# A change to a kernel

A Trainium2 kernel in raw Bass. Each change is traced through the code before it is run; then its result is given, and at the end why.

## The inputs

From the reference program:

~~~python
D_MODEL = 1024
BATCH = 1
SEQ = 256
DEPTH = 2
N_A_LAYERS = DEPTH // 2
N_B_LAYERS = DEPTH - N_A_LAYERS
POOL_WINDOWS = (2, 4, 8, 16)
N_POOL_GROUPS = len(POOL_WINDOWS)
POOL_GROUP = D_MODEL // N_POOL_GROUPS
N_HEADS = 16
QK_NOPE_DIM = 128
QK_ROPE_DIM = 64
QK_DIM = QK_NOPE_DIM + QK_ROPE_DIM
V_DIM = 128
Q_LORA_RANK = 256
KV_LORA_RANK = 128
ROPE_THETA = 10000.0
Q_BLOCK = 128
D_FF = 2816
RMS_EPS = 1e-6
N_EVEN = (DEPTH + 1) // 2
N_ODD = DEPTH // 2
N_NORMS = 6
D_FF_2 = ((8 * D_MODEL // 3 + 127) // 128) * 128
FFN_RES = 0.5
SB_HEADS = 8
SB_HEAD_DIM = 64
SB_WIDTH = SB_HEADS * SB_HEAD_DIM
SB_BLOCK = 128
CONV_CH = D_MODEL // 2
CONV_WIDTH = 31
EVEN_IN = 3 * SB_WIDTH + 2 * CONV_CH
EVEN_OUT = SB_WIDTH + CONV_CH
GLA_HEADS = 4
GLA_KEY = D_MODEL // 2
GLA_VAL = D_MODEL
GLA_DK = GLA_KEY // GLA_HEADS
GLA_DV = GLA_VAL // GLA_HEADS
GATE_RANK = 16
GATE_TAU = 16.0
GLA_CHUNK = 64
ODD_IN = 2 * GLA_KEY + 2 * GLA_VAL + GATE_RANK
NORM_EPS = 1e-6
def setup_inputs(seed=0):
    out = dict(first_inputs(seed))
    for name, value in second_inputs(seed + 1).items():
        if name != "x":
            out[name + "_2"] = value
    return out
def setup_inputs(seed=0):
    import zlib
    import numpy as np
    out = dict(_drawn_inputs(seed))
    spreads = {}
    factors = {'ffn_pre_norm': 2.786,
     'ffn_post_norm': 3.488,
     'kv_in_norm': 7.073,
     'ckv_norm': 7.119,
     'q_lora_norm': 8.0,
     'conv_ln_b_2': 3.471,
     'gla_b_gate_2': 8.0}
    for name, (base, spread) in spreads.items():
        noise = np.random.default_rng([zlib.crc32(name.encode()), seed]).standard_normal(out[name].shape)
        drawn = base * np.exp(spread * noise) if base else spread * noise
        out[name] = __import__('jax').numpy.asarray(drawn.astype(out[name].dtype))
    for name, factor in factors.items():
        out[name] = (out[name] * factor).astype(out[name].dtype)
    return out
~~~

## The kernel

This version passes the check below. Parts that the changes do not touch are left out, as marked.

~~~python
import concourse.bass as bass
from concourse import mybir
from contextlib import ExitStack
P = 128
TOKENS, D, F = 256, 1024, 2816
TT = TOKENS // P
KD = D // P
NF = F // P
HEADS, ROPE, NOPE = 16, 64, 128
GROUP = 4
SB_PAIRS = 4
CONV_W, CONV_TILES = 31, 4
POOL_REACH = 2 * P
GLA_HEADS, GLA_DV = 4, 256
LEVELS = 7
EPS = 1e-6
QK_SCALE = float(NOPE + ROPE) ** -0.5
STAGES = (("ffn", 0), ("pool", 0), ("ffn", 1), ("kv", 0), ("ffn", 2), ("mla", 0), ("ffn", 3), ("final", 0),
          ("ffn", 4), ("hyb", 0), ("ffn", 5), ("ffn", 6), ("gla", 0), ("ffn", 7))
A_TILES = {"ffn": NF, "pool": 1, "kv": 2, "mla": 13, "final": 0, "hyb": 14, "gla": 16}
B_TILES = {"ffn": NF, "mla": 4, "gla": 1}
PRE_GAINS = ("ffn0", "pool", "ffn1", "kv", "ffn2", "mla", "ffn3", "ffn4", "hyb", "ffn5", "ffn6", "gla", "ffn7")
COL = {name: KD * i for i, name in enumerate(PRE_GAINS)}
_at = KD * len(PRE_GAINS)
for _name, _n in (("ones", KD), ("ckv", 1), ("q_lora", 2), ("ln_g", 4), ("ln_b", 4), ("conv_b", 4),
                  ("conv_w", 4 * CONV_W), ("bias_row", 1)):
    COL[_name] = _at
    _at += _n
# ... lines 29 to 35 stand in the diff
        reuse = bool(plan) and plan[-1]["kind"] == "kv"
        late = kind == "ffn" and not reuse
        s = dict(at, kind=kind, i=i, name=name, second=second, reuse=reuse, late=late)
        pre = 0 if reuse else 2
        mid = {"kv": 2, "mla": 2, "hyb": 2, "gla": 8}.get(kind, 0)
        s["norm_mid"] = at["norm"] + pre
        s["norm_post"] = s["norm_mid"] + mid
        s["square_mid"] = at["square"] + pre * (1 if late else 2)
        s["square_post"] = s["square_mid"] + mid
        plan.append(s)
        at["a"] += A_TILES[kind]
        at["b"] += B_TILES.get(kind, 0)
# ... lines 48 to 53 stand in the diff
        at["y"] += kind not in ("kv", "final")
        at["scaled"] += kind != "final" and not reuse and not late
        at["deferred"] += late
    return plan, at
def build(nc, wa, wb, x, cols_in, rows_in, ident_in, trig_in, pool_in, penal_in, sb_in, gla_in, gate_in,
          out, stages=STAGES):
    f32, f32r = mybir.dt.float32, mybir.dt.float32r
    ALU, ACT, AX = mybir.AluOpType, mybir.ActivationFunctionType, mybir.AxisListType
# ... lines 62 to 68 stand in the diff
            return ctx.enter_context(nc.sbuf_tensor(name, shape, dt))
        def sem(name):
            return ctx.enter_context(nc.semaphore(name))
        rawA = [sb(f"rawA{i}", [P, 2048]) for i in range(2)]
# ... lines 73 to 79 left out
        xh = sb("xh", [P, KD, TOKENS], f32r)
        xl = sb("xl", [P, KD, TOKENS], f32r)
        act_s = sb("act_s", [P, 2, TOKENS])
# ... lines 83 to 86 left out
        cols = sb("cols", [P, NCOL])
        ident = sb("ident", [P, P])
        ident_r = sb("ident_r", [P, P], f32r)
        mask_r = sb("mask_r", [P, P], f32r)
        ms = sb("ms", [P, NORMS, 2])
        ms_eps = sb("ms_eps", [P, NORMS])
        rstd = sb("rstd", [P, NORMS])
# ... lines 94 to 96 left out
        ckvh = sb("ckvh", [P, TOKENS], f32r)
        ckvl = sb("ckvl", [P, TOKENS], f32r)
# ... lines 99 to 101 left out
        oh2 = sb("oh2", [P, 8, TOKENS], f32r)
        ol2 = sb("ol2", [P, 8, TOKENS], f32r)
        arena = sb("arena", [P, 15384])
        X = ctx.enter_context(nc.psum_tensor("X", [P, 4, 512], f32))
        Y = ctx.enter_context(nc.psum_tensor("Y", [P, 4, 512], f32))
        def y_tile(t):
            return Y[:, 2 * t:2 * t + 2, :].rearrange("p a b -> p (a b)")
        def x_tile(t):
            return X[:, 2 * t:2 * t + 2, :].rearrange("p a b -> p (a b)")
# ... lines 111 to 116 stand in the diff
            return X[:, k // 2, (k % 2) * TOKENS:(k % 2 + 1) * TOKENS]
        class Region:
            def __init__(self):
                self.at = 0
            def take(self, *shape):
# ... lines 122 to 124 left out
                a = arena[:, self.at:self.at + n]
# ... lines 126 to 140 left out
        kv_s = rg.take(2, P)
        kv_rot = rg.take(2, TOKENS)
        trig = arena[:, 14872:15384].rearrange("p (a b) -> p a b", b=TOKENS)
# ... lines 144 to 197 left out
        a_loaded = [sem(f"a_loaded{i}") for i in range(2)]
        b_loaded = [sem(f"b_loaded{i}") for i in range(2)]
        a_hi, a_lo, a_free = sem("a_hi"), sem("a_lo"), sem("a_free")
        head_loaded, head_hi, head_lo = sem("head_loaded"), sem("head_hi"), sem("head_lo")
        b_hi, b_lo, b_free = sem("b_hi"), sem("b_lo"), sem("b_free")
        x_loaded, const_loaded = [sem("x_loaded0"), sem("x_loaded1")], sem("const_loaded")
        phase_loaded = {k: sem(f"{k}_loaded") for k in ("pool", "mla", "hyb", "gla")}
# ... lines 205 to 211 stand in the diff
        vec_chain = sem("vec_chain")
        gate_psum, up_psum, silu_done = sem("gate_psum"), sem("up_psum"), sem("silu_done")
        prod_done, prod_hi, prod_lo = sem("prod_done"), sem("prod_hi"), sem("prod_lo")
        out_done = sem("out_done")
        kv_psum, kvs_done, ckv_t, ckv_hi, ckv_lo = (sem(n) for n in ("kv_psum", "kvs_done", "ckv_t", "ckv_hi", "ckv_lo"))
        k_rope_done, m_set = sem("k_rope_done"), sem("m_set")
        cq_psum, cqs_done, cq_t, cq_hi, cq_lo = (sem(n) for n in ("cq_psum", "cqs_done", "cq_t", "cq_hi", "cq_lo"))
        mproj_psum, mproj_free = sem("mproj_psum"), [sem("mproj_free0"), sem("mproj_free1")]
        mscore_psum, mmax_done, mexp_done, mp_done = (sem(n) for n in ("mscore_psum", "mmax_done", "mexp_done", "mp_done"))
        mp_t, mpt_done, mo_psum, mo_hi, mo_lo = (sem(n) for n in ("mp_t", "mpt_done", "mo_psum", "mo_hi", "mo_lo"))
        sg_psum, ssig_done, sgated, conv_done = (sem(n) for n in ("sg_psum", "ssig_done", "sgated", "conv_done"))
        sqk_psum, sqk_done, sv_psum, sv_done = (sem(n) for n in ("sqk_psum", "sqk_done", "sv_psum", "sv_done"))
        sz_psum, s_chain, sln_done, ssp_done = (sem(n) for n in ("sz_psum", "s_chain", "sln_done", "ssp_done"))
        sr_psum, sw_done, so_psum = (sem(n) for n in ("sr_psum", "sw_done", "so_psum"))
        smean_psum, scen_done, ssq_done = (sem(n) for n in ("smean_psum", "scen_done", "ssq_done"))
        srstd_psum, sxn_done, scs_done = (sem(n) for n in ("srstd_psum", "sxn_done", "scs_done"))
        s_zeroed = sem("s_zeroed")
        cat_hi, cat_lo = sem("cat_hi"), sem("cat_lo")
        gqk_psum, gqk_done, glr_psum, glr_done = (sem(n) for n in ("gqk_psum", "gqk_done", "glr_psum", "glr_done"))
        ggate_psum, g_chain, gln_done, ggl_done = (sem(n) for n in ("ggate_psum", "g_chain", "gln_done", "ggl_done"))
        ge_psum, gexp_done, gx_done, gs_psum, gsum_done = (sem(n) for n in ("ge_psum", "gexp_done", "gx_done", "gs_psum", "gsum_done"))
        gcross_psum, gcross_done, gv_psum, gv_done = (sem(n) for n in ("gcross_psum", "gcross_done", "gv_psum", "gv_done"))
        gr_gained, level_done, ggl_hi, ggl_lo = sem("gr_gained"), sem("level_done"), sem("ggl_hi"), sem("ggl_lo")
# ... lines 235 to 254 left out
        def wait_y(engine, s, t, half=1):
            engine.wait_ge(y_part, 4 * s["y"] + 2 * t + half + 1)
        def wait_h(engine, s, t, half=1):
# ... lines 258 to 263 left out
        def _(sp):
# ... lines 265 to 305 left out
            for t in range(TT):
                sp.wait_ge(h_done, 4 * (total["update"] - 1) + 2 * t + 2)
# ... lines 308 to 310 left out
        def _(pool):
# ... lines 312 to 315 left out
            def load_row(r):
# ... lines 317 to 319 left out
                if r >= 2:
                    before = [s for s in plan if s["name"] == ROW_USERS[r - 2]][0]
                    pool.wait_ge(h_done, 4 * before["update"] + 4)
                pool.dma_start(row_gain[r % 2][:, :], rows_in[r:r + 1, :].partition_broadcast(P)
                               ).then_inc(row_loaded[r % 2], 16)
            pool.wait_ge(a_hi, 1)
            load_row(0)
# ... lines 327 to 348 stand in the diff
                while pending:
                    load_row(pending.pop())
                for k in before_mixer:
                    if k not in kinds:
                        continue
                    pool.wait_ge(h_done, 4 * s["update"])
                    if k == "mla":
                        pool.dma_start(trig, trig_in).then_inc(phase_loaded[k], 16)
                        pool.dma_start(mask_r[:, :], penal_in).then_inc(phase_loaded[k], 16)
                        nc.gpsimd.tensor_copy(ident_r[:, :], ident[:, :]).then_inc(m_set, 1)
# ... lines 359 to 368 left out
                                       ).then_inc(phase_loaded[k], 16)
                if s["kind"] == "gla":
                    for t in range(TT):
                        pool.wait_ge(gr_done, t + 1)
# ... lines 373 to 382 stand in the diff
                        pending.append(r + 2)
        @block.scalar
        def _(act):
            warmed = []
# ... lines 387 to 390 left out
            def split_A(n, p, part=None):
                if isinstance(n, int) and n >= NA:
                    return
                if part != 1 or isinstance(n, int) and n == 0:
                    act.wait_ge(a_loaded[p], loads(n, p))
                    act.wait_ge(a_free, n + 1)
                cut = slice(0, 2 * D) if part is None else slice(D * part, D * part + D)
                ins = nc.scalar.activation(hiA[p][:, cut], rawA[p][:, cut], ACT.Copy)
                if part != 0:
                    ins.then_inc(a_hi, 1)
            def split_B(n, p):
                act.wait_ge(b_loaded[p], loads(n, p))
                act.wait_ge(b_free, n + 1)
                nc.scalar.activation(hiB[p][:, :], rawB[p][:, :], ACT.Copy).then_inc(b_hi, 1)
            def mean_square(n, src, junk, scale, part=0):
                nc.scalar.activation(junk, src, ACT.Square, scale=scale,
                                     accum_out=ms[:, n, part:part + 1]).then_inc(ms_done, 1)
            def norm_in(s):
                if not s["reuse"]:
                    for t in range(TT):
                        for half in range(2):
                            wait_h(act, s, t, half)
# ... lines 413 to 422 stand in the diff
                    for half in range(2):
                        wait_y(act, s, t, half)
                        if t:
                            act.wait_ge(ms_done, s["square_post"] + half + 1)
                        junk = (act_s, act_h)[half].rearrange("p a b -> p (a b)")
                        mean_square(s["norm_post"] + t, Y[:, 2 * t + half, :], junk, D ** -0.5, half)
            def ffn(s):
                a, b, e = s["a"], s["b"], NF * s["ffn"]
                warm(ACT.Silu)
                if a == 0:
# ... lines 433 to 442 stand in the diff
                split_B(b, b % 2)
                def step(f, p, first=False, last=False):
                    if first:
                        split_A(a + 2, a % 2, 0)
                        if s["late"]:
                            act.wait_ge(root_psum, s["deferred"] + 1)
                            nc.scalar.activation(root, Y[:, 0, 0:TOKENS], ACT.Copy).then_inc(root_done, 1)
# ... lines 450 to 452 left out
                    if s["late"]:
                        act.wait_ge(gate_scaled, NF * s["deferred"] + 1 + f)
                        nc.scalar.activation(act_s[:, p, :], act_s[:, p, :], ACT.Silu).then_inc(silu_done, 1)
                    else:
                        act.wait_ge(gate_psum, e + 1 + f)
                        nc.scalar.activation(act_s[:, p, :], X[:, 2 * p, 0:TOKENS], ACT.Silu).then_inc(silu_done, 1)
                    act.wait_ge(prod_done, e + 1 + f)
                    nc.scalar.activation(act_hh[:, p, :], act_h[:, p, :], ACT.Copy).then_inc(prod_hi, 1)
# ... lines 461 to 468 left out
                step(NF - 1, 1, last=True)
                if s["second"]:
                    norm_out(s)
            def pooling(s):
                norm_in(s)
                xt_hi(s, "pool")
                split_A(s["a"] + 1, (s["a"] + 1) % 2)
            def latent(s):
# ... lines 477 to 489 stand in the diff
                xt_hi(s, "mla")
                split_A(a + 1, (a + 1) % 2)
                split_B(b, b % 2)
                def values(g):
                    for t in range(TT):
                        act.wait_ge(mproj_psum, 8 * g + 1 + t)
                        nc.scalar.activation(m_v[:, g % 2, t, :], X[:, t, :], ACT.Copy
# ... lines 497 to 501 left out
                for k in range(2):
                    act.wait_ge(cq_t, k + 1)
                    nc.scalar.activation(cqh[:, k, :], X[:, 2 + k, 0:TOKENS], ACT.Copy,
                                         scale=cols[:, COL["q_lora"] + k:COL["q_lora"] + k + 1]).then_inc(cq_hi, 1)
# ... lines 506 to 642 left out
            def gla(s):
# ... lines 644 to 661 left out
                for t in range(TT):
                    act.wait_ge(ggate_psum, t + 1)
                    sl = slice(512 * t, 512 * t + 512)
                    nc.scalar.activation(g_abs[:, sl], Y[:, 1 + t, :], ACT.Abs).then_inc(g_chain, 1)
                for t in range(TT):
                    sl = slice(512 * t, 512 * t + 512)
# ... lines 668 to 670 left out
                for t in range(TT):
                    sl = slice(512 * t, 512 * t + 512)
# ... lines 673 to 710 left out
                    mean_square(s["norm_mid"] + c, y_tile(t)[:, GLA_DV * i:GLA_DV * (i + 1)],
                                act_s[:, c % 2, :], GLA_DV ** -0.5)
# ... lines 713 to 740 left out
        def _(dve):
            chain = [0]
            def link(ins, now=True):
                chain[0] += 1
                ins.then_inc(vec_chain, 1)
                if now:
                    dve.wait_ge(vec_chain, chain[0])
            def split_A(n, p):
                if isinstance(n, int) and n >= NA:
                    return
                dve.wait_ge(a_hi, n + 1)
                nc.vector.tensor_tensor(loA[p][:, :], rawA[p][:, :], hiA[p][:, :].bitcast(f32),
                                        ALU.subtract).then_inc(a_lo, 1)
            def split_B(n, p):
                dve.wait_ge(b_hi, n + 1)
                nc.vector.tensor_tensor(loB[p][:, :], rawB[p][:, :], hiB[p][:, :].bitcast(f32),
                                        ALU.subtract).then_inc(b_lo, 1)
            def add_eps(n, square, halves=True):
                dve.wait_ge(ms_done, square)
                nc.vector.tensor_scalar(ms_eps[:, n:n + 1], ms[:, n, 0:1], ms[:, n, 1:2] if halves else EPS,
                                        EPS if halves else None, ALU.add, *([ALU.add] if halves else [])
                                        ).then_inc(eps_done, 1)
            def norm_in(s, dst=None, src=None):
                for t in range(TT):
                    add_eps(s["norm"] + t, s["square"] + 2 * t + 2)
                for t in range(TT):
                    n = s["norm"] + t
                    dve.wait_ge(rstd_done, n + 1)
                    nc.vector.tensor_scalar((dst or diag)(t), src(t) if src else ident[:, :], rstd[:, n:n + 1],
                                            None, ALU.mult).then_inc(diag_done, 1)
# ... lines 771 to 778 stand in the diff
                dve.wait_ge(row_loaded[r % 2], 16 * (r // 2 + 1))
                return row_gain[r % 2]
            def update(s, factor):
                if not s["second"]:
                    for t in range(TT):
                        for half in range(2):
                            cut = HALF[half]
                            wait_y(dve, s, t, half)
                            nc.vector.scalar_tensor_tensor(h[:, t, cut], Y[:, 2 * t + half, :], factor, h[:, t, cut],
                                                           ALU.mult, ALU.add).then_inc(h_done, 1)
                    return
                gain = wait_row(s)
                chain0 = chain[0]
                def weighted(t, half):
                    cut = HALF[half]
                    dve.wait_ge(ms_done, s["square_post"] + 2 * t + half + 1)
                    link(nc.vector.scalar_tensor_tensor(xs[:, t, cut], Y[:, 2 * t + half, :], factor, gain[:, cut],
                                                        ALU.mult, ALU.mult), now=False)
                def add(t, half):
                    cut, n = HALF[half], s["norm_post"] + t
                    dve.wait_ge(vec_chain, chain0 + 2 * t + half + 1)
                    dve.wait_ge(rstd_done, n + 1)
                    nc.vector.scalar_tensor_tensor(h[:, t, cut], xs[:, t, cut], rstd[:, n:n + 1], h[:, t, cut],
                                                   ALU.mult, ALU.add).then_inc(h_done, 1)
                weighted(0, 0)
                weighted(0, 1)
                add(0, 0)
                weighted(1, 0)
                add(0, 1)
                weighted(1, 1)
                add(1, 0)
                add(1, 1)
            def ffn(s):
                a, b, e = s["a"], s["b"], NF * s["ffn"]
                if a == 0:
# ... lines 814 to 825 stand in the diff
                def step(f, p, first=False, last=False):
                    split_B(b + f, (b + p) % 2)
                    up = X[:, 2 * p + 1, 0:TOKENS]
                    if s["late"]:
                        if first:
                            dve.wait_ge(root_done, s["deferred"] + 1)
                        dve.wait_ge(gate_psum, e + 1 + f)
                        nc.vector.tensor_tensor(act_s[:, p, :], X[:, 2 * p, 0:TOKENS], root, ALU.mult
                                                ).then_inc(gate_scaled, 1)
                        dve.wait_ge(up_psum, e + 1 + f)
                        nc.vector.tensor_tensor(act_h[:, p, :], up, root, ALU.mult).then_inc(up_scaled, 1)
                        dve.wait_ge(up_scaled, NF * s["deferred"] + 1 + f)
                        up = act_h[:, p, :]
                    dve.wait_ge(silu_done, e + 1 + f)
                    dve.wait_ge(up_psum, e + 1 + f)
# ... lines 841 to 843 left out
                    nc.vector.tensor_tensor(act_hl[:, p, :], act_h[:, p, :], act_hh[:, p, :].bitcast(f32),
                                            ALU.subtract).then_inc(prod_lo, 1)
# ... lines 846 to 855 left out
            def pooling(s):
# ... lines 857 to 860 left out
                gain = wait_row(s)
                for t in range(TT):
                    for half in range(2):
# ... lines 864 to 866 left out
                        nc.vector.tensor_tensor(h[:, t, cut], xs[:, t, cut], h[:, t, cut], ALU.add).then_inc(h_done, 1)
            def final(s):
                gain = wait_row(s)
                for t in range(TT):
                    n = s["norm"] + t
                    add_eps(n, s["square"] + 2 * t + 2)
                    dve.wait_ge(rstd_done, n + 1)
                    for half in range(2):
                        cut = HALF[half]
                        nc.vector.scalar_tensor_tensor(h[:, t, cut], h[:, t, cut], rstd[:, n:n + 1], gain[:, cut],
                                                       ALU.mult, ALU.mult).then_inc(h_done, 1)
            def rotate(out_ap, straight, swapped, tmp, done):
                chain[0] += 2
                nc.vector.tensor_tensor(tmp[:, 0, :], straight, trig[:, 0, :], ALU.mult).then_inc(vec_chain, 1)
                nc.vector.tensor_tensor(tmp[:, 1, :], swapped, trig[:, 1, :], ALU.mult).then_inc(vec_chain, 1)
                dve.wait_ge(vec_chain, chain[0])
                nc.vector.tensor_tensor(out_ap, tmp[:, 0, :], tmp[:, 1, :], ALU.add).then_inc(done, 1)
            def latent(s):
# ... lines 885 to 911 stand in the diff
                xt_lo(s, "mla")
                split_A(a + 1, (a + 1) % 2)
                split_B(b, b % 2)
                for t in range(TT):
                    n = s["norm_mid"] + t
                    add_eps(n, s["square_mid"] + t + 1, halves=False)
                    dve.wait_ge(rstd_done, n + 1)
                    nc.vector.tensor_scalar(cq_s[:, t, :], Y[:, 2 + t, 0:2 * P], rstd[:, n:n + 1], None, ALU.mult
# ... lines 920 to 1058 left out
            def gla(s):
# ... lines 1060 to 1080 left out
                        add_eps(s["norm_mid"] + c, s["square_mid"] + c + 1, halves=False)
                def head_out(lo, hi):
                    for c in range(lo, hi):
                        i, t = GLA_ORDER[c]
                        n = s["norm_mid"] + c
                        sl = slice(GLA_DV * i, GLA_DV * (i + 1))
# ... lines 1087 to 1130 left out
            for s in plan:
                {"ffn": ffn, "pool": pooling, "kv": latent, "mla": mla, "final": final, "hyb": hyb,
                 "gla": gla}[s["kind"]](s)
        @block.tensor
        def _(pe):
            owed = []
            def say(ins):
                if owed:
                    ins.then_inc(owed.pop(0), 1)
# ... lines 1140 to 1160 stand in the diff
                        wait_h(pe, s, t, 1)
                    if s["late"]:
                        if k == 0:
                            wait_h(pe, s, t, 0)
                        ins = nc.tensor.transpose(dst, src, ident[:, :])
                    else:
                        ins = nc.tensor.matmul(dst, src, diag(t), start=True, stop=True)
                    if k == 0:
                        say(ins)
                    if t == TT - 1:
                        ins.then_inc(xt_psum, 1)
            def wait_x(s, k=KD - 1):
                pe.wait_ge(xl_done, KD * s["xt"] + k + 1)
            def wait_A(n):
                pe.wait_ge(a_lo, n + 1)
            def column_block(n, j, width, out_ap):
                wh = bank_view(hiA[n % 2], width, KD, P)
                wl = bank_view(loA[n % 2], width, KD, P)
# ... lines 1179 to 1185 stand in the diff
                for j, dst in enumerate((out_ap, other_ap)):
                    if n or j:
                        wait_A(n)
                    wh, wl = bank_view(hiA[n % 2], 2, KD, P), bank_view(loA[n % 2], 2, KD, P)
# ... lines 1190 to 1198 stand in the diff
                wl = bank_view(loA[n % 2], rows, width)
                for t in range(TT):
                    for half in range(width // 512):
                        if t and half and last_half:
                            last_half()
                        for r in range(rows):
                            ah, al = act_of(k0 + r)
                            sl = slice(512 * half, 512 * half + 512)
                            ins = by_tokens(dst(t, half), ah[:, P * t:P * t + P], al[:, P * t:P * t + P],
# ... lines 1208 to 1210 left out
                    if t == 0 and between:
                        between()
# ... lines 1213 to 1215 left out
                    ins.then_inc(a_free, 1)
            def x_of(k):
                return xh[:, k, :], xl[:, k, :]
            def y_half(t, half):
# ... lines 1220 to 1226 stand in the diff
                    for k in range(KD):
# ... lines 1228 to 1234 stand in the diff
                        n = s["norm"] + t
                        pe.wait_ge(rstd_done, n + 1)
                        ins = mm(Y[:, 0, P * t:P * t + P], rstd[:, n:n + 1].broadcast_to([P, P]), ident[:, :],
                                 start=True, stop=True)
# ... lines 1239 to 1246 left out
                def down_half(p, t, half, first=False, last=False):
                    pb = (b + p) % 2
                    sl = slice(512 * half, 512 * half + 512)
                    return by_tokens(y_half(t, half), act_hh[:, p, P * t:P * t + P],
                                     act_hl[:, p, P * t:P * t + P], hiB[pb][:, sl], loB[pb][:, sl], first, last)
                def down(f, p, first=False):
                    pe.wait_ge(b_lo, b + 1 + f)
                    pe.wait_ge(prod_lo, e + 1 + f)
                    for t in range(TT):
# ... lines 1256 to 1264 stand in the diff
                    down(2 * j - 1, 1)
                    gate_up(2 * j + 1, 1)
                    down(2 * j, 0)
                gate_up(NF - 2, 0)
# ... lines 1269 to 1277 left out
                for half in range(2):
                    down_half(1, 0, half, last=True).then_inc(y_part, 1)
                down_half(0, 1, 1).then_inc(b_free, 1)
                for half in range(2):
                    down_half(1, 1, half, last=True).then_inc(y_part, 1)
                owed.append(b_free)
            def pooling(s):
                for k in range(KD):
                    if k == 0:
                        pe.wait_ge(diag_done, 2 * s["scaled"] + 2)
# ... lines 1288 to 1295 left out
                wh = bank_view(hiA[n % 2], 4, 2, 256)
                wl = bank_view(loA[n % 2], 4, 2, 256)
                for t in range(TT):
                    for g in range(4):
                        for r in range(2):
                            ah, al = x_of(2 * g + r)
# ... lines 1302 to 1307 left out
            def latent(s):
                transposes(s, 0)
                transposes(s, 1)
                for j in range(2):
                    n = s["a"] + j
                    wait_A(n)
                    wh = bank_view(hiA[n % 2], 4, 512)
                    wl = bank_view(loA[n % 2], 4, 512)
                    for t in range(TT):
                        for r in range(4):
                            k = 4 * j + r
# ... lines 1319 to 1343 stand in the diff
                transposes(s, 1)
                def bank(g, c):
                    if 4 * g + c // 2:
                        pe.wait_ge(mproj_free[c % 2], 4 * g + c // 2)
# ... lines 1348 to 1356 left out
                wh, wl = bank_view(hiA[a % 2], KD, 256), bank_view(loA[a % 2], KD, 256)
                for t in range(TT):
                    for k in range(KD):
                        if t == 0:
                            wait_x(s, k)
                        ah, al = x_of(k)
# ... lines 1363 to 1366 left out
                pe.wait_ge(k_rope_done, 2)
# ... lines 1368 to 1406 left out
                def scores(i):
# ... lines 1408 to 1414 left out
                    for t in range(TT):
                        keys = P * (t + 1)
                        dst = X[:, 2 + i % 2, P * t:P * t + keys]
# ... lines 1418 to 1430 left out
                def weigh(i):
# ... lines 1432 to 1437 left out
                    dst = Y[:, 2 + i % 2, 0:TOKENS]
# ... lines 1439 to 1457 left out
            def hyb(s):
# ... lines 1459 to 1468 left out
                def values(n, j, between=None):
                    wait_A(n)
                    wh, wl = bank_view(hiA[n % 2], 4, 512), bank_view(loA[n % 2], 4, 512)
                    for t in range(TT):
                        for r in range(4):
                            ah, al = x_of(4 * j + r)
# ... lines 1475 to 1507 left out
                def weigh(i):
# ... lines 1509 to 1512 left out
                    dst = Y[r, 2 + p % 2, 0:TOKENS]
# ... lines 1514 to 1557 left out
                for j in range(4):
# ... lines 1559 to 1562 left out
                    row_tile(a + 10 + j, 2 * j, 2, D, x_of, y_half, j == 0, j == 3, marks=j == 3,
                             between=(last_pairs, means, None, None)[j])
                    if j == 1:
                        variances()
            def gla(s):
# ... lines 1568 to 1579 left out
                wh, wl = bank_view(hiB[b % 2], KD, P), bank_view(loB[b % 2], KD, P)
# ... lines 1581 to 1591 left out
                def value_tile(n, j, mark):
                    wait_A(n)
                    wh, wl = bank_view(hiA[n % 2], 2, D), bank_view(loA[n % 2], 2, D)
                    for t in range(TT):
                        for half in range(2):
                            for r in range(2):
                                ah, al = x_of(2 * j + r)
                                sl = slice(512 * half, 512 * half + 512)
# ... lines 1600 to 1616 left out
                def head_products(c):
                    i, t = GLA_ORDER[c]
                    sl = slice(GLA_DV * i, GLA_DV * (i + 1))
# ... lines 1620 to 1686 left out
def shape_constants():
    import numpy as np
    i = np.arange(P)
    ident = np.eye(P, dtype=np.float32)
# ... lines 1691 to 1694 left out
    trig = np.stack([np.concatenate([c, c, c, c]), np.concatenate([-s, s, -s, s])], 1).astype(np.float32)
# ... lines 1696 to 1703 left out
    before = (i[:, None] < i[None, :]).astype(np.float32)
# ... lines 1705 to 1721 left out
def lay_out(w):
# ... lines 1723 to 1736 left out
    for kind, i in STAGES:
# ... lines 1738 to 1788 left out
    cols = np.concatenate([col(v) for v in pre] + [np.ones((P, KD), np.float32), col(w["ckv_norm"]),
# ... lines 1790 to 1795 left out
    ident, trig, pool, causal, sbc, gla = shape_constants()
    return dict(wa=wa, wb=wb, x=w["x"].reshape(TT, P, D), cols=cols, rows=rows, ident=ident, trig=trig, pool=pool,
                causal=causal, sb=sbc, gla=gla, gate=gate)
# ... lines 1799 to 1811 left out
~~~

## The check

Each version is built for the chip and then run in the instruction-level simulator with its race detector on. The run must end, and the outputs must be finite and agree with the reference within bounds. A version can fail by a data race, a semaphore race, a deadlock, NaN or inf, wrong values, a read of memory that it has not written, or a refusal by the build. The simulator fills memory that was never written with NaN and refuses most reads of bytes that still belong to an earlier tile.

## Change 1, to the kernel above

~~~diff
--- before.py
+++ after.py
@@ -29,7 +29,7 @@
 NCOL = _at
 ROW_USERS = ("pool", "final", "ffn4", "hyb", "ffn5", "ffn6", "gla", "ffn7")
 def stage_plan(stages):
-    plan, at = [], dict(a=0, b=0, update=0, norm=0, square=0, xt=0, ffn=0, row=0, y=0, scaled=0, deferred=0)
+    plan, at = [], dict(a=0, b=0, update=0, norm=0, square=0, xt=0, ffn=0, row=0, y=0, scaled=0, deferred=0, turned=0)
     for kind, i in stages:
         name = kind + str(i) if kind == "ffn" else kind
         second = kind in ("hyb", "gla") or (kind == "ffn" and i >= 4)
@@ -48,6 +48,7 @@
         at["norm"] += pre + mid + (2 if second else 0)
         at["square"] = s["square_post"] + (4 if second else 0)
         at["xt"] += kind != "final"
+        at["turned"] += kind != "final" and not reuse
         at["ffn"] += kind == "ffn"
         at["row"] += name in ROW_USERS
         at["update"] += kind != "kv"
@@ -62,7 +63,6 @@
     plan, total = stage_plan(stages)
     NA, NB, NORMS = total["a"], total["b"], total["norm"]
     kinds = [s["kind"] for s in plan]
-    KV_SCALED = plan[kinds.index("kv")]["scaled"]
     ctx = ExitStack()
     with ctx:
         def sb(name, shape, dt=f32):
@@ -111,6 +111,10 @@
         def x_slot(k):
             bank = (X[:, 0, :], Y[:, 0, :], X[:, 1, :], Y[:, 1, :], X[:, 2, :], X[:, 3, :], X[:, 2, :], X[:, 3, :])[k]
             return bank[:, TOKENS * (k // 6):TOKENS * (k // 6 + 1)]
+        def tokens_h(s):
+            return oh2 if s["reuse"] else xh
+        def tokens_l(s):
+            return ol2 if s["reuse"] else xl
         def diag(t):
             return xs[:, t, 0:P]
         def x_pair(k):
@@ -205,7 +209,7 @@
         row_loaded = [sem("row_loaded0"), sem("row_loaded1")]
         half_set = sem("half_set")
         ms_done, eps_done, rstd_done = sem("ms_done"), sem("eps_done"), sem("rstd_done")
-        post_eps = sem("post_eps")
+        sum_eps = sem("sum_eps")
         diag_done, xt_psum, xh_done, xl_done = sem("diag_done"), sem("xt_psum"), sem("xh_done"), sem("xl_done")
         y_part, h_done = sem("y_part"), sem("h_done")
         root_psum, root_done, gate_scaled, up_scaled = (sem(n) for n in ("root_psum", "root_done", "gate_scaled", "up_scaled"))
@@ -327,22 +331,28 @@
             if "pool" in kinds:
                 pool.dma_start(pool_c, pool_in).then_inc(phase_loaded["pool"], 16)
             load_row(1)
-            pending, eps_taken, post_taken = [], [0], [0]
+            pending, eps_taken, sums_taken = [], [0], [0]
             for s in plan:
                 def power(n):
                     nc.gpsimd.tensor_tensor(rstd[:, n:n + 1], ms_eps[:, n:n + 1], minus_half[:, :],
                                             ALU.pow).then_inc(rstd_done, 1)
+                def whole_power(n, square):
+                    sums_taken[0] += 1
+                    pool.wait_ge(ms_done, square)
+                    nc.gpsimd.tensor_scalar(ms_eps[:, n:n + 1], ms[:, n, 0:1], EPS, None, ALU.add).then_inc(sum_eps, 1)
+                    pool.wait_ge(sum_eps, sums_taken[0])
+                    power(n)
                 def powers(lo, hi):
                     for n in range(lo, hi):
                         eps_taken[0] += 1
                         pool.wait_ge(eps_done, eps_taken[0])
                         power(n)
-                def post_power(n, square):
-                    post_taken[0] += 1
+                def sum_power(n, square):
+                    sums_taken[0] += 1
                     pool.wait_ge(ms_done, square)
                     nc.gpsimd.tensor_scalar(ms_eps[:, n:n + 1], ms[:, n, 0:1], ms[:, n, 1:2], EPS, ALU.add, ALU.add
-                                            ).then_inc(post_eps, 1)
-                    pool.wait_ge(post_eps, post_taken[0])
+                                            ).then_inc(sum_eps, 1)
+                    pool.wait_ge(sum_eps, sums_taken[0])
                     power(n)
                 before_mixer = {"ffn1": ("mla",), "final": ("hyb",), "ffn5": ("gla",)}.get(s["name"], ())
                 powers(s["norm"], s["norm_mid"])
@@ -373,10 +383,14 @@
                         r4 = g_r[:, t, :].rearrange("p (a b) -> p a b", b=GLA_DV)
                         nc.gpsimd.tensor_tensor(r4, r4, g_ng.unsqueeze(1).broadcast_to([P, GLA_HEADS, GLA_DV]),
                                                 ALU.mult).then_inc(gr_gained, 1)
-                powers(s["norm_mid"], s["norm_post"])
+                if s["kind"] == "kv":
+                    for t in range(TT):
+                        whole_power(s["norm_mid"] + t, s["square_mid"] + t + 1)
+                else:
+                    powers(s["norm_mid"], s["norm_post"])
                 if s["second"]:
                     for t in range(TT):
-                        post_power(s["norm_post"] + t, s["square_post"] + 2 * t + 2)
+                        sum_power(s["norm_post"] + t, s["square_post"] + 2 * t + 2)
                 if s["name"] in ROW_USERS:
                     r = ROW_USERS.index(s["name"])
                     if r + 2 < len(ROW_USERS):
@@ -413,10 +427,14 @@
                             mean_square(s["norm"] + t, h[:, t, HALF[half]], Y[:, 2 * t + half, :], D ** -0.5, half)
             def xt_hi(s, gain):
                 for k in range(KD):
-                    act.wait_ge(xt_psum, KD * s["xt"] + (k + 1 if k < 4 else KD))
+                    if s["reuse"]:
+                        if k == 0:
+                            act.wait_ge(xl_done, KD * s["xt"])
+                    else:
+                        act.wait_ge(xt_psum, KD * s["turned"] + (k + 1 if k < 4 else KD))
                     if k >= 6:
                         act.wait_ge(xl_done, KD * s["xt"] + k - 1)
-                    nc.scalar.activation(xh[:, k, :], x_slot(k), ACT.Copy,
+                    nc.scalar.activation(tokens_h(s)[:, k, :], x_slot(k), ACT.Copy,
                                          scale=cols[:, COL[gain] + k:COL[gain] + k + 1]).then_inc(xh_done, 1)
             def norm_out(s):
                 for t in range(TT):
@@ -433,10 +451,15 @@
                     act.wait_ge(head_loaded, 16)
                     act.wait_ge(a_free, 1)
                     nc.scalar.activation(hiA[0][:, 0:D], rawA[0][:, 0:D], ACT.Copy).then_inc(head_hi, 1)
-                xt_hi(s, s["name"])
+                if s["reuse"]:
+                    latent_squares(plan[plan.index(s) - 1])
+                else:
+                    xt_hi(s, s["name"])
                 if a == 0:
                     split_A(0, 0, 1)
                 split_A(a + 1, (a + 1) % 2)
+                if s["reuse"]:
+                    latent_hi()
                 if s["late"]:
                     for t in range(TT):
                         mean_square(s["norm"] + t, h[:, t, :], xs[:, t, :], D ** -0.5)
@@ -477,13 +500,16 @@
                 norm_in(s)
                 xt_hi(s, "kv")
                 split_A(s["a"] + 1, (s["a"] + 1) % 2)
+                xt_hi(plan[plan.index(s) + 1], "ffn2")
+                split_A(s["a"] + 2, (s["a"] + 2) % 2)
+            def latent_squares(s):
                 for t in range(TT):
                     act.wait_ge(kv_psum, t + 1)
-                    mean_square(s["norm_mid"] + t, Y[:, 2 + t, 0:P], X[:, t, 0:P], P ** -0.5)
+                    mean_square(s["norm_mid"] + t, Y[:, 2, P * t:P * t + P], act_s[:, t, 0:P], P ** -0.5)
+            def latent_hi():
                 act.wait_ge(ckv_t, 1)
-                nc.scalar.activation(ckvh[:, :], X[:, 2, 0:TOKENS], ACT.Copy,
+                nc.scalar.activation(ckvh[:, :], Y[:, 0, 0:TOKENS], ACT.Copy,
                                      scale=cols[:, COL["ckv"]:COL["ckv"] + 1]).then_inc(ckv_hi, 1)
-                split_A(s["a"] + 2, (s["a"] + 2) % 2)
             def mla(s):
                 a, b = s["a"], s["b"]
                 norm_in(s)
@@ -771,8 +797,9 @@
             def xt_lo(s, gain):
                 for k in range(KD):
                     dve.wait_ge(xh_done, KD * s["xt"] + k + 1)
-                    nc.vector.scalar_tensor_tensor(xl[:, k, :], x_slot(k), cols[:, COL[gain] + k:COL[gain] + k + 1],
-                                                   xh[:, k, :].bitcast(f32), ALU.mult, ALU.subtract
+                    nc.vector.scalar_tensor_tensor(tokens_l(s)[:, k, :], x_slot(k),
+                                                   cols[:, COL[gain] + k:COL[gain] + k + 1],
+                                                   tokens_h(s)[:, k, :].bitcast(f32), ALU.mult, ALU.subtract
                                                    ).then_inc(xl_done, 1)
             def wait_row(s):
                 r = ROW_USERS.index(s["name"])
@@ -814,12 +841,17 @@
                     dve.wait_ge(head_hi, 1)
                     nc.vector.tensor_tensor(loA[0][:, 0:D], rawA[0][:, 0:D], hiA[0][:, 0:D].bitcast(f32), ALU.subtract
                                             ).then_inc(head_lo, 1)
-                xt_lo(s, s["name"])
+                if s["reuse"]:
+                    latent_tail(plan[plan.index(s) - 1])
+                else:
+                    xt_lo(s, s["name"])
                 if a == 0:
                     dve.wait_ge(a_hi, 1)
                     nc.vector.tensor_tensor(loA[0][:, D:2 * D], rawA[0][:, D:2 * D],
                                             hiA[0][:, D:2 * D].bitcast(f32), ALU.subtract).then_inc(a_lo, 1)
                 split_A(a + 1, (a + 1) % 2)
+                if s["reuse"]:
+                    latent_lo()
                 if s["late"]:
                     for t in range(TT):
                         add_eps(s["norm"] + t, s["square"] + t + 1, halves=False)
@@ -885,27 +917,29 @@
                 norm_in(s)
                 xt_lo(s, "kv")
                 split_A(s["a"] + 1, (s["a"] + 1) % 2)
-                for t in range(TT):
-                    n = s["norm_mid"] + t
-                    add_eps(n, s["square_mid"] + t + 1, halves=False)
-                    dve.wait_ge(rstd_done, n + 1)
-                    nc.vector.tensor_scalar(kv_s[:, t, :], Y[:, 2 + t, 0:P], rstd[:, n:n + 1], None, ALU.mult
-                                            ).then_inc(kvs_done, 1)
+                xt_lo(plan[plan.index(s) + 1], "ffn2")
+                split_A(s["a"] + 2, (s["a"] + 2) % 2)
+            def latent_tail(s):
                 dve.wait_ge(phase_loaded["mla"], 32)
                 dve.wait_ge(kv_psum, 3)
                 chain[0] += 2
-                nc.vector.tensor_tensor(kv_rot[:, 0, :], Y[:, 0, 0:TOKENS], trig[:, 0, :], ALU.mult).then_inc(vec_chain, 1)
-                nc.vector.tensor_tensor(kv_rot[:, 1, :], Y[:, 1, 0:TOKENS], trig[:, 1, :], ALU.mult).then_inc(vec_chain, 1)
+                nc.vector.tensor_tensor(kv_rot[:, 0, :], Y[:, 3, 0:TOKENS], trig[:, 0, :], ALU.mult).then_inc(vec_chain, 1)
+                nc.vector.tensor_tensor(kv_rot[:, 1, :], Y[:, 3, TOKENS:512], trig[:, 1, :], ALU.mult).then_inc(vec_chain, 1)
+                for t in range(TT):
+                    n = s["norm_mid"] + t
+                    dve.wait_ge(rstd_done, n + 1)
+                    nc.vector.tensor_scalar(kv_s[:, t, :], Y[:, 2, P * t:P * t + P], rstd[:, n:n + 1], None, ALU.mult
+                                            ).then_inc(kvs_done, 1)
                 dve.wait_ge(vec_chain, chain[0])
                 dve.wait_ge(m_set, 2)
                 for r in range(2):
                     rows = slice(64 * r, 64 * r + 64)
                     nc.vector.tensor_tensor(k_rope[rows, r, :], kv_rot[rows, 0, :], kv_rot[rows, 1, :], ALU.add
                                             ).then_inc(k_rope_done, 1)
+            def latent_lo():
                 dve.wait_ge(ckv_hi, 1)
-                nc.vector.scalar_tensor_tensor(ckvl[:, :], X[:, 2, 0:TOKENS], cols[:, COL["ckv"]:COL["ckv"] + 1],
+                nc.vector.scalar_tensor_tensor(ckvl[:, :], Y[:, 0, 0:TOKENS], cols[:, COL["ckv"]:COL["ckv"] + 1],
                                                ckvh[:, :].bitcast(f32), ALU.mult, ALU.subtract).then_inc(ckv_lo, 1)
-                split_A(s["a"] + 2, (s["a"] + 2) % 2)
             def mla(s):
                 a, b = s["a"], s["b"]
                 norm_in(s)
@@ -1140,21 +1174,17 @@
                 return ins
             def mm(*args, **kw):
                 return say(nc.tensor.matmul(*args, **kw))
-            def by_weights(out_ap, wh, wl, k, first, last):
-                mm(out_ap, wh, xh[:, k, :], start=first, stop=False)
-                mm(out_ap, wh, xl[:, k, :], start=False, stop=False)
-                return mm(out_ap, wl, xh[:, k, :], start=False, stop=last)
+            def by_weights(out_ap, wh, wl, k, first, last, th=xh, tl=xl):
+                mm(out_ap, wh, th[:, k, :], start=first, stop=False)
+                mm(out_ap, wh, tl[:, k, :], start=False, stop=False)
+                return mm(out_ap, wl, th[:, k, :], start=False, stop=last)
             def by_tokens(out_ap, ah, al, wh, wl, first, last):
                 mm(out_ap, ah, wh, start=first, stop=False)
                 mm(out_ap, ah, wl, start=False, stop=False)
                 return mm(out_ap, al, wh, start=False, stop=last)
             def transposes(s, t):
-                if s["reuse"] and t == 0:
-                    pe.wait_ge(ckv_lo, 1)
-                    pe.wait_ge(k_rope_done, 2)
-                first = KV_SCALED if s["reuse"] else s["scaled"]
                 if not s["late"]:
-                    pe.wait_ge(diag_done, 2 * first + t + 1)
+                    pe.wait_ge(diag_done, 2 * s["scaled"] + t + 1)
                 for k in range(KD):
                     dst, src = x_slot(k)[:, P * t:P * t + P], h[:, t, P * k:P * k + P]
                     if k == 3 and s["late"]:
@@ -1179,7 +1209,7 @@
                 for k in range(KD):
                     ins = by_weights(out_ap, wh[:, j, k, :], wl[:, j, k, :], k, k == 0, k == KD - 1)
                 return ins
-            def first_block(s, out_ap, other_ap, done, other_done):
+            def first_block(s, out_ap, other_ap, done, other_done, between=None):
                 n = s["a"]
                 if n == 0:
                     pe.wait_ge(head_lo, 1)
@@ -1190,9 +1220,12 @@
                     for k in range(KD):
                         if j == 0:
                             wait_x(s, k)
-                        ins = by_weights(dst, wh[:, j, k, :], wl[:, j, k, :], k, k == 0, k == KD - 1)
+                        ins = by_weights(dst, wh[:, j, k, :], wl[:, j, k, :], k, k == 0, k == KD - 1,
+                                         tokens_h(s), tokens_l(s))
                     if j or done:
                         ins.then_inc(other_done if j else done, 1)
+                    if j == 0 and between:
+                        between()
                 owed.append(a_free)
             def row_tile(n, k0, rows, width, act_of, dst, first, last, marks=False, between=None, last_half=None):
                 wh = bank_view(hiA[n % 2], rows, width)
@@ -1220,7 +1253,14 @@
                 return Y[:, 2 * t + half, :]
             def ffn(s):
                 a, b, e = s["a"], s["b"], NF * s["ffn"]
-                transposes(s, 0)
+                def latent_turned():
+                    for t in range(TT):
+                        pe.wait_ge(kvs_done, t + 1)
+                        ins = nc.tensor.transpose(Y[:, 0, P * t:P * t + P], kv_s[:, t, :], ident[:, :])
+                    ins.then_inc(ckv_t, 1)
+                if not s["reuse"]:
+                    transposes(s, 0)
+                    transposes(s, 1)
                 def block_of(f, p, j, between=None):
                     pa = (a + p) % 2
                     wh, wl = bank_view(hiA[pa], 2, KD, P), bank_view(loA[pa], 2, KD, P)
@@ -1228,7 +1268,7 @@
                         if k == 5 and between:
                             between()
                         ins = by_weights(X[:, 2 * p + j, 0:TOKENS], wh[:, j, k, :], wl[:, j, k, :], k,
-                                         k == 0, k == KD - 1)
+                                         k == 0, k == KD - 1, tokens_h(s), tokens_l(s))
                     ins.then_inc((gate_psum, up_psum)[j], 1)
                 def roots():
                     for t in range(TT):
@@ -1256,9 +1296,12 @@
                         for half in range(2):
                             ins = down_half(p, t, half, first)
                     ins.then_inc(b_free, 1)
-                transposes(s, 1)
-                first_block(s, X[:, 0, 0:TOKENS], X[:, 1, 0:TOKENS], gate_psum, up_psum)
+                first_block(s, X[:, 0, 0:TOKENS], X[:, 1, 0:TOKENS], gate_psum, up_psum,
+                            latent_turned if s["reuse"] else None)
                 gate_up(1, 1, fresh=True)
+                if s["reuse"]:
+                    pe.wait_ge(ckv_lo, 1)
+                    pe.wait_ge(k_rope_done, 2)
                 down(0, 0, first=True)
                 with pe.Fori(1, NF // 2 - 1) as j:
                     gate_up(2 * j, 0)
@@ -1319,25 +1362,19 @@
                             if t == 0:
                                 wait_x(s, k)
                             ah, al = x_of(k)
-                            ins = by_tokens(Y[:, 2 + t, 0:P], ah[:, P * t:P * t + P], al[:, P * t:P * t + P],
-                                            wh[:, r, 0:P], wl[:, r, 0:P], k == 0, k == KD - 1)
+                            ins = by_tokens(Y[:, 2, P * t:P * t + P], ah[:, P * t:P * t + P], al[:, P * t:P * t + P],
+                                            wh[:, r, 0:P], wl[:, r, 0:P], k == 0 and t == 0, k == KD - 1 and t == 1)
                         if j == 1:
                             ins.then_inc(kv_psum, 1)
                     for q in range(2):
                         for r in range(4):
                             k = 4 * j + r
                             sl = slice(P + P * q, 2 * P + P * q)
-                            ins = by_weights(Y[:, q, 0:TOKENS], wh[:, r, sl], wl[:, r, sl], k,
-                                             k == 0, k == KD - 1)
+                            ins = by_weights(Y[:, 3, TOKENS * q:TOKENS * q + TOKENS], wh[:, r, sl], wl[:, r, sl], k,
+                                             k == 0 and q == 0, k == KD - 1 and q == 1)
                     if j == 1:
                         ins.then_inc(kv_psum, 1)
                     owed.append(a_free)
-                for t in range(TT):
-                    pe.wait_ge(kvs_done, t + 1)
-                    ins = nc.tensor.transpose(X[:, 2, P * t:P * t + P], kv_s[:, t, :], ident[:, :])
-                    if t == 0:
-                        say(ins)
-                ins.then_inc(ckv_t, 1)
             def mla(s):
                 a, b = s["a"], s["b"]
                 transposes(s, 0)
~~~

### Trace

1. The hunks, in order.
   - `turned` counts stages that really transpose. `KV_SCALED` is dropped. `tokens_h/l` choose `oh2/ol2` for the reuse stage, which is ffn2.
   - Semaphore `post_eps` becomes `sum_eps`. Pool gains `whole_power` for the kv norm.
   - `xt_hi`/`xt_lo` write the chosen pair. ACT and DVE run them for ffn2 inside `latent`.
   - Latent squares, the `ckvh`/`ckvl` split and `k_rope` move into ffn2. The junk goes to `act_s`, and the turned latent goes to Y bank 0.
   - PE: the kv products move from Y banks 2 and 3 (one per t) into Y bank 2, columns 0:128 and 128:256. The rope products move from Y banks 0 and 1 into Y bank 3, columns 0:256 and 256:512. ffn2 skips its transposes and turns the latent between the gate and up blocks.

2. Transpose counts. PE raises `xt_psum` 8 times per stage that calls `transposes`. ffn2 no longer calls it, and `turned` skips reuse and final. For kv, ACT waits `KD*turned + k+1` for k < 4 and `KD*turned + KD` from k = 4 on; for the following mla, `turned` has grown by one only. `xh_done` and `xl_done` still count ffn2, matching `xt`. The counts agree.

3. Does the second `xt_hi` meet other users of its banks? The slots are X0, Y0, X1, Y1, X2, X3, X2, X3. During kv, PE writes only Y2 and Y3. At k=0, ACT waits `xl_done >= KD*xt`, so DVE has finished all kv slots. At k=6 it waits for `KD*xt+5`, so DVE has read slot 4 of X2. At k=7, slot 5 of X3 is done. These reads stay apart by bank. That k>=6 wait separates two readers of disjoint columns and is needed only because they share a bank.

4. First block of ffn2. `wait_x(s, 0)` needs slot 0 read by DVE, and the gate writes X0, whose only slot is 0. By k=7 all slots are read, so the up block in X1, `gate_up(1)` in X2/X3 and the turned latent in Y0 follow every slot read. `oh2`/`ol2` are written before they are read, because `xl_done` follows both writes.

5. Accumulation bits. In j=0, the t=0, k=0 product of Y2 carries `start`. It clears the bank, and t=1 then writes columns 128:256 with clear bits, so it overwrites. Its first matmul comes after that start and no second start appears; the j=1 products add. Y3 does the same over q. The Trainium skill's PSUM page allows one clearing matmul with disjoint columns. Values are right.

6. Deadlock. ACT in kv: `split_A(a+2)` waits `a_free >= a+3`. The existing pattern maps this to tile a being released, by the first matmul of j=1, which needs only tile a+1. In ffn2, PE's first matmul releases kv's second tile, so `split_A` of ffn2's a+1 can run. ACT's squares precede it. Pool's `whole_power` waits `square_mid+1`, then +2, and DVE scales `kv_s`. PE then turns both halves and raises `ckv_t`, ACT splits `ckvh`, DVE `ckvl`, and PE passes `ckv_lo` before `down`. No cycle appears.

7. Pool eps. `eps_taken` no longer counts kv's middle norms, and DVE no longer raises `eps_done` for them. `sum_eps` has one counter and one producer, with a wait after each increment. `ms[:, n, 0:1]` is written by ACT before `ms_done`. All are SBUF operands, legal on Pool.

8. Reuse of Y. Before `down(0, 0, first=True)` PE waits `ckv_lo` and `k_rope_done >= 2`. Y0's readers end with `ckvl`, Y3's with `vec_chain` before `k_rope`. Y2's DVE reads ended before the turning. `act_s[:, t, 0:P]` takes ACT's junk after ffn1's products were consumed, and ACT's later Silu rewrites it behind ACT's wait for `ckv_t`, which follows both squares through `ms_done`, `rstd_done` and `kvs_done`. These close.

9. Question: who touches Y bank 2 at once? PE in j=1 runs t=0, r=0..3 (12 matmuls) and raises `kv_psum` to 1. It goes directly to t=1, writing `Y[:, 2, 128:256]` with 12 more and raising `kv_psum` to 2. ACT does `act.wait_ge(kv_psum, t + 1)`, with t=0 a wait for 1, then reads `Y[:, 2, 0:128]`. Partitions are all 128 on both sides. Formerly t=0 lay in bank 2 and t=1 in bank 3.

10. Could ACT's earlier work order this read after t=1? Before `latent_squares`, ACT ran ffn2's `xt_hi`, whose last waits are on `xl_done`, and `split_A(a+2)`, whose wait is met at the first matmul of j=1. `warm(ACT.Silu)` is printed without a body; nothing printed there waits on PE. No wait reaches `kv_psum` 2. The delay of the split makes overlap less likely in time but orders nothing.

11. A second pair in the same bank. Pool's t=0 power needs only `ms_done >= square_mid + 1`. DVE then reads `Y[:, 2, 0:128]` after `rstd_done`. ACT's t=1 square reads `Y[:, 2, 128:256]` and raises only `square_mid + 2`, which DVE's first read does not await. DVE's `kv_psum >= 3` orders PE alone. So DVE and ACT reads of one bank are unordered too.

12. Bank 3 by contrast: DVE waits for `kv_psum` 3, after both rope halves, so that bank is closed.

13. Weighing. The bytes in steps 9 and 11 are disjoint, so values would agree. The PSUM page states that two engines on one bank and quadrant collide, whatever columns they touch, reads against reads included. Steps 9 and 10 leave PE's write and ACT's read of Y2 unordered; the check counts a bank conflict as a race. The doubt is whether the detector judges by order or by actual overlap, since ACT usually arrives late. The forecast is a bank race on Y2, first between PE's t=1 products and ACT's t=0 square.

Verdict before the run: it fails with a data race (chance of passing: 27 in 100).

### Result

The version failed with a data race.

~~~text
PsumBankConflict: PSUM bank conflict (core 0): Activation READ(Y) and the earlier PE WRITE(Y) both use PSUM bank 6, partitions 0-31, and nothing orders them: the earlier instruction is PE instruction #2828 and engine Activation is only synchronized with PE instructions through #2816.
Prior Instruction I-5610 :  PE Matmult out=[dt.float32@Y_set+1152:[[2048, 128], [1, 128]]] in=[dt.float32r@hiA0_set+1536:[[2048, 128], [1, 128]], dt.float32r@xl_set+1920:[[2048, 128], [1, 128]]] start_tensor_calc=False stop_tensor_calc=True tile_size=(128, 128) tile_position=(0, 0)  update:S[kv_psum]++1
Current Instruction I-997 : ACT Activation wait:S[kv_psum]>=1 out=[dt.float32@act_s_set:[[512, 128], [1, 128]], dt.float32@ms_set+16:[[104, 128], [1, 1]]] in=[dt.float32@Y_set+1024:[[2048, 128], [1, 128]], 0, 0.08838834764831845, 0] func=ActivationFunctionType.Square  update:S[ms_done]++1
~~~

## Trying a fix

Step 9: bank 6 is Y2; ACT's wait for `kv_psum` 1 covers PE #2816, while #2828, twelve matmuls later, ends t=1 at Y+1152. ACT must await count 2. Step 11's DVE/ACT pair needs `ms_done` at `square_mid + 2` before DVE reads Y2.

~~~diff
--- before.py
+++ after.py
@@ -505,5 +505,5 @@
             def latent_squares(s):
                 for t in range(TT):
-                    act.wait_ge(kv_psum, t + 1)
+                    act.wait_ge(kv_psum, TT)
                     mean_square(s["norm_mid"] + t, Y[:, 2, P * t:P * t + P], act_s[:, t, 0:P], P ** -0.5)
             def latent_hi():
@@ -926,4 +926,5 @@
                 nc.vector.tensor_tensor(kv_rot[:, 0, :], Y[:, 3, 0:TOKENS], trig[:, 0, :], ALU.mult).then_inc(vec_chain, 1)
                 nc.vector.tensor_tensor(kv_rot[:, 1, :], Y[:, 3, TOKENS:512], trig[:, 1, :], ALU.mult).then_inc(vec_chain, 1)
+                dve.wait_ge(ms_done, s["square_mid"] + TT)
                 for t in range(TT):
                     n = s["norm_mid"] + t
~~~

PE's last write to Y2 now precedes both ACT squares, and both squares precede DVE's scaling. No new cycle appears: PE reaches `kv_psum` 2 without needing the squares, and ACT raises `ms_done` twice without needing `latent_tail`. No count changes. The remaining risk is a second fault that the first report hid, perhaps in left-out lines that share the arena or `oh2`/`ol2`; the printed order speaks for a pass. Chance of passing: 83 in 100.

The patched version passed the check.

The run confirms that the two waits together remove the reported conflict, without a deadlock or wrong values; the patched version was not run on a chip. No run tested either wait alone, so none shows that the check would have reported the DVE and ACT pair. The patch cures the fault and gives up two overlaps within Y2: ACT's t=0 square with PE's t=1 products, and DVE's t=0 scaling with ACT's t=1 square. The forecast's "PE's last write to Y2" holds for the kv products only: `down` writes Y2 again.

## Why change 1 failed

The deciding rule is in the Trainium skill's PSUM page: two engines on one bank and quadrant at once collide, even at disjoint columns. Before the change t=1 lay in the next bank, `Y[:, 2 + t, 0:P]`, so the staggered waits were enough. A chip could be harmed: if the accesses overlap, error 1004 comes and reads mostly return wrong data. Whether they overlap in time here is not run.

The trace in hindsight. The verdict before the run was right. Steps 9 and 10 decided it: a wait for 1 before reading bank 2, and no earlier printed ACT wait that reaches `kv_psum` 2.

Step 3's "PE writes only Y2 and Y3" holds only after kv's transposes, which write the slots themselves.

Step 8 is false where it says "Y2's DVE reads ended before the turning". PE's loop waits `kvs_done` for t+1, so the t=0 transpose needs only the first read. The t=1 read of Y2 may still run, harmlessly, since the transpose writes Y0.

Step 11's DVE and ACT pair was real by the code, though the message does not name it. The patched version orders it.

Step 13's doubt is settled: the detector judges by order. Its "so values would agree" does not hold on a chip, where a collision can spoil a read although the bytes are disjoint. Step 6 took the release count partly from a pattern with left-out lines. Its "needs only tile a+1" is false too: the first matmul of j=1 also follows `wait_x(s, k)` at k=4, which ACT and DVE meet in kv's `xt_hi` and `xt_lo`, before their splits, so no cycle comes of it.

To carry over. When a change packs results of successive steps into one PSUM bank, check every staggered wait on them: where they share a quadrant of the bank, a reader of the first part on another engine must also be ordered with the write of the later part, before it or behind it, and two reading engines with each other, even at disjoint columns.
